# Hybrid layer: gated linear recurrence plus windowed attention, prompt and samples

A Trainium2 kernel in Tile, and a series of changes to it. Each change is traced through the code, then its result is given.

The kernel works through 4,096 prompt rows in eleven chunks, the first of 256 rows plus eight sample rows and the others of 384. Phase A normalises and transposes each chunk, projects it, applies a four-tap convolution and a gated recurrence, and writes half of `mix_d`. Phase B reloads the transposed input from `xT_d`, projects keys, values, queries and gates, and runs a 128-key window of attention block by block into the other half. A last loop multiplies `mix_d` by the output weights, normalises and adds the residual. Operands are split into high and low `F32R` parts so that several matmuls make one accurate product; tagged slots and tracked tile accesses order the engines and the DMAs.

## The inputs

The reference program's inputs, by name, type and shape:

~~~text
x_prompt: float32 [1, 4096, 1024]
x_sample: float32 [8, 1, 1024]
state_conv: float32 [1, 8, 3, 512]
state_rnn: float32 [1, 8, 512]
cache_k_win: float32 [1, 8, 128, 2, 64]
cache_v_win: float32 [1, 8, 128, 2, 64]
norm_pre: float32 [1, 1024]
norm_post: float32 [1, 1024]
w_in: float32 [1, 1024, 2304]
conv_w: float32 [1, 4, 512]
conv_b: float32 [1, 512]
w_gate_a: float32 [1, 8, 64, 64]
b_gate_a: float32 [1, 512]
w_gate_x: float32 [1, 8, 64, 64]
b_gate_x: float32 [1, 512]
lru_lambda: float32 [1, 512]
attn_sinks: float32 [1, 8]
rel_bias: float32 [32, 8]
w_out: float32 [1, 1024, 1024]
~~~

## The kernel

This version passes the check below.

~~~python
import math
from contextlib import ExitStack
import concourse.bass as bass
import concourse.tile as tile
from concourse import mybir
from concourse.masks import make_identity
from concourse._compat import with_exitstack
F32 = mybir.dt.float32
F32R = mybir.dt.float32r
U8 = mybir.dt.uint8
AF = mybir.ActivationFunctionType
ALU = mybir.AluOpType
P = 128
D = 1024
KD = D // P
DR = 512
HD = 64
NH = 8
EPS = 1e-6
BIG = 1e30
NSAMP = 8
SEQ = 4096
FIRST = 256
STEP = 384
def chunk_list():
    out = [(0, FIRST, NSAMP)]
    t = FIRST
    while t < SEQ:
        n = min(STEP, SEQ - t)
        out.append((t, n, 0))
        t += n
    return out
@with_exitstack
def hymba_kernel(ctx: ExitStack, tc: tile.TileContext, ins, outs):
    nc = tc.nc
    (x_p, x_s, st_conv, st_rnn, ck, cv, norm_pre, norm_post, w_in, conv_w, conv_b,
     w_ga, b_ga, w_gx, b_gx, lam, sinks, rel_bias, w_out, onehot) = ins
    (y_p, y_s, o_convp, o_rnnp, o_kp, o_vp, o_convs, o_rnns, o_ks, o_vs) = outs
    x_p = x_p.rearrange("b s d -> (b s) d")
    y_p = y_p.rearrange("b s d -> (b s) d")
    x_s = x_s.rearrange("b s d -> (b s) d")
    y_s = y_s.rearrange("b s d -> (b s) d")
    w_in_v = w_in[0].rearrange("(k p) e -> p k e", p=P)
    w_out_v = w_out[0].rearrange("(e p) d -> p e d", p=P)
    chunks = chunk_list()
    NCH = len(chunks)
    act = nc.scalar.activation
    const = ctx.enter_context(tc.tile_pool(name="const", bufs=1))
    wpool = ctx.enter_context(tc.tile_pool(name="wpool", bufs=8))
    xpool = ctx.enter_context(tc.tile_pool(name="xpool", bufs=10))
    stage = ctx.enter_context(tc.tile_pool(name="stage", bufs=2))
    dram = ctx.enter_context(tc.tile_pool(name="dram", bufs=1, space=bass.MemoryType.DRAM))
    pcms = [tc.tile_pool(name=n, bufs=1, space=bass.MemoryType.PSUM) for n in ("psa0", "psa1", "psa2")]
    ps = [c.__enter__() for c in pcms]
    def ps_mm(n):
        if phase[0] == "A":
            return ps[0].tile([P, 512], F32, tag="mm", name=n, bufs=4)
        return ps[2].tile([P, 512], F32, tag="mm", name=n, bufs=2)
    def ps_s(n):
        if phase[0] == "A":
            return ps[1].tile([P, 1024], F32, tag="s", name=n, bufs=1)
        return ps[0].tile([P, 1024], F32, tag="s", name=n, bufs=2)
    def ps_t(n):
        if phase[0] == "A":
            return ps[2].tile([P, 512], F32, tag="t", name=n, bufs=2)
        return ps[1].tile([P, 512], F32, tag="t", name=n, bufs=1)
    def ps_v(n):
        if phase[0] == "A":
            return ps_t(n)
        return ps[1].tile([P, 512], F32, tag="v", name=n, bufs=1)
    phase = ["A"]
    xT_d = [dram.tile([P, KD, n + s], F32, name=f"xT_d{i}") for i, (_, n, s) in enumerate(chunks)]
    mix_d = [dram.tile([P, KD, n + s], F32, name=f"mix_d{i}") for i, (_, n, s) in enumerate(chunks)]
    rb_d = dram.tile([NH, 256], F32, name="rb_d")
    ident = const.tile([P, P], F32, name="ident")
    make_identity(nc, ident)
    def load_w(src, n, pool, bufs=None):
        ws = stage.tile([P, KD, P], F32, tag="ws", name=f"ws_{n}")
        nc.sync.dma_start(ws, src)
        wh = pool.tile([P, KD, P], F32R, tag="wh", name=f"wh_{n}", bufs=bufs)
        wl = pool.tile([P, KD, P], F32R, tag="wl", name=f"wl_{n}", bufs=bufs)
        act(wh, ws, AF.Copy)
        nc.vector.tensor_sub(wl, ws, wh)
        return wh, wl
    def load_w_in(m, pool=None, bufs=None):
        return load_w(w_in_v[:, :, m * P:(m + 1) * P], f"in{m}", pool or wpool, bufs)
    def load_w_out(e):
        return load_w(w_out_v[:, e, :].rearrange("p (k c) -> p k c", c=P), f"out{e}", wpool)
    def mm3(out, wh, wl, xh, xl, first, last):
        nc.tensor.matmul(out, wh, xh, start=first, stop=False)
        nc.tensor.matmul(out, wh, xl, start=False, stop=False)
        nc.tensor.matmul(out, wl, xh, start=False, stop=last)
    def project(w, xs, W, n):
        pm = ps_mm(n)
        for k in range(KD):
            mm3(pm[:, :W], w[0][:, k, :], w[1][:, k, :], xs[0][k], xs[1][k], k == 0, k == KD - 1)
        return pm
    mhalf = const.tile([P, 1], F32, name="mhalf")
    nc.vector.memset(mhalf, -0.5)
    def rstd(pool, ss, rows, n):
        rs = pool.tile([P, 1], F32, tag="rs", name=f"rs_{n}", bufs=4)
        nc.vector.tensor_scalar(ss[:rows], ss[:rows], EPS, None, op0=ALU.add)
        nc.gpsimd.tensor_tensor(rs[:rows], ss[:rows], mhalf[:rows], op=ALU.pow)
        return rs
    def load_A(pool, ci):
        t0, npt, ns = chunks[ci]
        tiles = [(x_p[t0 + i * P:t0 + (i + 1) * P, :], P, i * P) for i in range(npt // P)]
        if ns:
            tiles.append((x_s, ns, npt))
        xn = []
        for j, (src, rows, off) in enumerate(tiles):
            xs = pool.tile([P, D], F32, tag="xs", name=f"xs_{ci}_{j}", bufs=4)
            nc.sync.dma_start(xs[:rows], src)
            sq = pool.tile([P, D], mybir.dt.bfloat16, tag="sq", name=f"sq_{ci}_{j}", bufs=1)
            ss = pool.tile([P, 1], F32, tag="ss", name=f"ss_{ci}_{j}", bufs=4)
            act(sq[:rows], xs[:rows], AF.Square, scale=1.0 / 32.0, accum_out=ss[:rows])
            rs = rstd(pool, ss, rows, f"{ci}_{j}")
            nc.gpsimd.tensor_scalar(xs[:rows], xs[:rows], rs[:rows], 1.0, op0=ALU.mult, op1=ALU.mult)
            xn.append((xs, rows, off))
        return xn
    def prep_A(ci, xn):
        t0, npt, ns = chunks[ci]
        W = npt + ns
        xh, xl = [], []
        for k in range(KD):
            pt = (ps_t if k % 2 else ps_v)(f"pt_{ci}_{k}")
            for xs, rows, off in xn:
                nc.tensor.transpose(pt[:, off:off + rows], xs[:rows, k * P:(k + 1) * P], ident[:rows, :rows])
            xt = stage.tile([P, STEP], F32, tag="xf", name=f"xt_{ci}_{k}", bufs=4)
            act(xt[:, :W], pt[:, :W], AF.Copy, scale=gpre[:, k:k + 1])
            nc.sync.dma_start(xT_d[ci][:, k, :], xt[:, :W])
            h, l = split_x(xt[:, :W], W, f"{ci}_{k}")
            xh.append(h)
            xl.append(l)
        return xh, xl
    def split_x(src, W, n, on_act=False):
        h = xpool.tile([P, STEP], F32R, tag="xh", name=f"xh_{n}")
        l = xpool.tile([P, STEP], F32R, tag="xl", name=f"xl_{n}")
        if on_act:
            act(h[:, :W], src, AF.Copy)
        else:
            nc.vector.tensor_copy(h[:, :W], src)
        nc.vector.tensor_sub(l[:, :W], src, h[:, :W])
        return h[:, :W], l[:, :W]
    cms = [tc.tile_pool(name=n, bufs=1) for n in ("pa_late", "pa", "prep")]
    pal, pa, prep = [c.__enter__() for c in cms]
    xn = load_A(prep, 0)
    def project2(w1, w2, xs, W, n):
        p1, p2 = ps_mm(n + "_1"), ps_mm(n + "_2")
        for k in range(KD):
            for pm, w in ((p1, w1), (p2, w2)):
                mm3(pm[:, :W], w[0][:, k, :], w[1][:, k, :], xs[0][k], xs[1][k], k == 0, k == KD - 1)
        return p1, p2
    grow = stage.tile([KD, P], F32, tag="xf", name="grow", bufs=4)
    nc.sync.dma_start(grow, norm_pre.rearrange("o (k p) -> (o k) p", p=P))
    cp0 = ps_t("cp0")
    nc.tensor.transpose(cp0[:, 0:KD], grow, ident[:KD, :KD])
    gpre = const.tile([P, KD], F32, name="gpre")
    nc.vector.tensor_copy(gpre, cp0[:, 0:KD])
    AORDER = (0, 4, 1, 5, 2, 6, 3, 7)
    wA = {m: load_w_in(m) for m in AORDER[:2]}
    xA = prep_A(0, xn)
    crow = stage.tile([32, P], F32, tag="xf", name="crow", bufs=4)
    nc.sync.dma_start(crow[0:16, :], conv_w.rearrange("o t (c p) -> (o t c) p", p=P))
    nc.sync.dma_start(crow[16:20, :], conv_b.rearrange("o (c p) -> (o c) p", p=P))
    nc.sync.dma_start(crow[20:24, :], b_ga.rearrange("o (c p) -> (o c) p", p=P))
    bgx_v = b_gx.rearrange("o (c h p) -> (o c) h p", h=2, p=HD)
    for half in range(2):
        nc.sync.dma_start(crow[24:28, half * HD:(half + 1) * HD], bgx_v[:, 1 - half, :])
    nc.sync.dma_start(crow[28:32, :], lam.rearrange("o (c p) -> (o c) p", p=P))
    cp = ps_t("cp")
    nc.tensor.transpose(cp[:, 0:32], crow, ident[:32, :32])
    cT = const.tile([P, 32], F32, name="cT")
    nc.vector.tensor_copy(cT, cp[:, 0:32])
    cw = cT[:, 0:16].rearrange("p (t c) -> p t c", c=4)
    cb = cT[:, 16:20]
    lamT = cT[:, 28:32]
    hba = const.tile([P, 4], F32, name="hba")
    hbx = const.tile([P, 4], F32, name="hbx")
    nc.vector.tensor_scalar(hba, cT[:, 20:24], 0.5, None, op0=ALU.mult)
    nc.vector.tensor_scalar(hbx, cT[:, 24:28], 0.5, None, op0=ALU.mult)
    sp2 = const.tile([P, 4], F32, name="sp2")
    sp4n = const.tile([P, 4], F32, name="sp4n")
    spt = prep.tile([P, 20, 4], F32, name="spt")
    spp = [spt[:, k] for k in range(20)]
    nl = spp.pop()
    nc.vector.tensor_scalar(nl, lamT, -1.0, None, op0=ALU.mult)
    al = spp.pop()
    nc.vector.tensor_tensor(al, lamT, nl, op=ALU.max)
    u = spp.pop()
    act(u, al, AF.Exp, scale=-1.0)
    z = spp.pop()
    nc.vector.tensor_scalar(z, u, 2.0, None, op0=ALU.add)
    rz = spp.pop()
    nc.vector.reciprocal(rz, z)
    zz = spp.pop()
    nc.vector.tensor_mul(zz, u, rz)
    z2 = spp.pop()
    nc.vector.tensor_mul(z2, zz, zz)
    q = spp.pop()
    nc.vector.tensor_scalar(q, z2, 1.0 / 15.0, None, op0=ALU.mult)
    for j, c in enumerate((13.0, 11.0, 9.0, 7.0, 5.0, 3.0)):
        qn = spp.pop()
        nc.vector.scalar_tensor_tensor(qn, q, 1.0 / c, z2, op0=ALU.add, op1=ALU.mult)
        q = qn
    at = spp.pop()
    nc.vector.scalar_tensor_tensor(at, q, 1.0, zz, op0=ALU.add, op1=ALU.mult)
    rl = spp.pop()
    nc.vector.tensor_scalar(rl, nl, 0.0, None, op0=ALU.max)
    sp = spp.pop()
    nc.vector.scalar_tensor_tensor(sp, at, 2.0, rl, op0=ALU.mult, op1=ALU.add)
    nc.vector.tensor_scalar(sp2, sp, 2.0, None, op0=ALU.mult)
    nc.vector.tensor_scalar(sp4n, sp, -4.0, None, op0=ALU.mult)
    hprev = [None] * 4
    xrprev = [None] * 4
    lo, hi = slice(0, HD), slice(HD, P)
    def proj_A(pool, ci, c, ws, xs):
        t0, npt, ns = chunks[ci]
        W = npt + ns
        pm, pmg = project2(ws[c], ws[4 + c], xs, W, f"pr_{ci}_{c}")
        xr = pool.tile([P, STEP + 4], F32, tag="xr", name=f"xr_{ci}_{c}", bufs=3)
        if ci:
            nc.gpsimd.tensor_copy(xr[:, 0:3], xrprev[c])
        else:
            nc.gpsimd.memset(xr[:, 0:3], 0.0)
        act(xr[:, 3:3 + W], pm[:, :W], AF.Copy)
        xrprev[c] = const.tile([P, 3], F32, tag=f"xh{c}", name=f"xh_{ci}_{c}", bufs=2)
        nc.gpsimd.tensor_copy(xrprev[c], xr[:, npt:npt + 3])
        xc = pool.tile([P, STEP], F32, tag="xc", name=f"xc_{ci}_{c}", bufs=3)
        nc.gpsimd.tensor_scalar(xc[:, :npt], xr[:, 0:npt], cw[:, 0, c:c + 1], cb[:, c:c + 1],
                                op0=ALU.mult, op1=ALU.add)
        for t in range(1, 4):
            nc.vector.scalar_tensor_tensor(xc[:, :npt], xr[:, t:t + npt], cw[:, t, c:c + 1], xc[:, :npt],
                                           op0=ALU.mult, op1=ALU.add)
        if ns:
            o = xc[:, npt:W]
            act(o, scT[:, c, 0, :], AF.Identity, scale=cw[:, 0, c:c + 1], bias=cb[:, c:c + 1])
            for t in range(1, 4):
                src = scT[:, c, t, :] if t < 3 else xr[:, 3 + npt:3 + W]
                nc.vector.scalar_tensor_tensor(o, src, cw[:, t, c:c + 1], o, op0=ALU.mult, op1=ALU.add)
            nc.gpsimd.tensor_copy(xrs[:, c, :], xr[:, 3 + npt:3 + W])
        xk = pool.tile([P, 2, STEP], F32R, tag="xk", name=f"xk_{ci}_{c}", bufs=2)
        nc.vector.tensor_copy(xk[lo, 0, :W], xc[lo, :W])
        nc.vector.tensor_copy(xk[hi, 1, :W], xc[hi, :W])
        nc.vector.tensor_sub(xk[hi, 0, :W], xc[lo, :W], xk[lo, 0, :W])
        nc.vector.tensor_sub(xk[lo, 1, :W], xc[hi, :W], xk[hi, 1, :W])
        pm = pmg
        th = pool.tile([P, STEP], F32, tag="thg", name=f"thg_{ci}_{c}", bufs=2)
        act(th[:, :W], pm[:, :W], AF.Tanh, scale=0.5)
        sg = pal.tile([P, STEP], F32, tag="sg", name=f"sg_{ci}_{c}", bufs=5)
        nc.vector.scalar_tensor_tensor(sg[:, :W], th[:, :W], 1.0, pm[:, :W], op0=ALU.add, op1=ALU.mult)
        return xc, xk, sg
    def rnn_A(pool, ci, c, uu, xc, xk, sg):
        t0, npt, ns = chunks[ci]
        W = npt + ns
        pg = ps_s(f"gt_{ci}_{c}")
        for par in range(2):
            o = pg[:, par * 512:par * 512 + W]
            nc.tensor.matmul(o, gwh[:, 2 * c + par, :], xk[:, par, :W], start=True, stop=False)
            nc.tensor.matmul(o, gwl[:, 2 * c + par, :], xk[:, par, :W], start=False, stop=True)
        def wt(tag, bufs=2, pool=pool):
            return pool.tile([P, STEP], F32, tag=tag, name=f"{tag}_{ci}_{c}", bufs=bufs)[:, :W]
        thr, thi = wt("thr"), wt("thi", 5, pal)
        act(thr[lo], pg[lo, 0:W], AF.Tanh, scale=0.5, bias=hba[lo, c:c + 1])
        act(thr[hi], pg[hi, 512:512 + W], AF.Tanh, scale=0.5, bias=hba[hi, c:c + 1])
        act(thi[lo], pg[hi, 0:W], AF.Tanh, scale=0.5, bias=hbx[hi, c:c + 1])
        act(thi[hi], pg[lo, 512:512 + W], AF.Tanh, scale=0.5, bias=hbx[lo, c:c + 1])
        tt, aa = wt("tt"), wt("aa", 5, pal)
        act(tt, thr, AF.Tanh, scale=sp2[:, c:c + 1], bias=sp2[:, c:c + 1])
        act(thr, thr, AF.Exp, scale=sp4n[:, c:c + 1], bias=sp4n[:, c:c + 1])
        nc.vector.scalar_tensor_tensor(thr, thr, 1.0, tt, op0=ALU.add, op1=ALU.mult)
        nc.gpsimd.tensor_scalar(aa, thr, -1.0, 1.0, op0=ALU.mult, op1=ALU.add)
        nc.vector.scalar_tensor_tensor(uu[:, c, :W], thr, 2.0, thr, op0=ALU.subtract, op1=ALU.mult)
        nc.vector.scalar_tensor_tensor(thi, thi, 1.0, xc[:, :W], op0=ALU.add, op1=ALU.mult)
        return aa, thi, sg
    def scan_A(pool, ci, uu, parts):
        t0, npt, ns = chunks[ci]
        W = npt + ns
        act(uu[:, :, :W], uu[:, :, :W], AF.Sqrt, scale=-0.25)
        for c, (aa, ix, sg) in enumerate(parts):
            nc.gpsimd.tensor_mul(ix, ix, uu[:, c, :W])
            hh = pal.tile([P, STEP], F32, tag="hh", name=f"hh_{ci}_{c}", bufs=4)
            nc.vector.tensor_tensor_scan(hh[:, :npt], aa[:, :npt], ix[:, :npt], hprev[c] if ci else 0.0,
                                         op0=ALU.mult, op1=ALU.add)
            hprev[c] = const.tile([P, 1], F32, tag=f"hl{c}", name=f"hl_{ci}_{c}", bufs=2)
            nc.gpsimd.tensor_copy(hprev[c], hh[:, npt - 1:npt])
            if ns:
                o = hh[:, npt:W]
                nc.vector.tensor_mul(o, aa[:, npt:W], h0T[:, c, :])
                nc.vector.tensor_add(o, o, ix[:, npt:W])
                nc.gpsimd.tensor_copy(hs[:, c, :], o)
            nc.vector.scalar_tensor_tensor(hh[:, :W], hh[:, :W], 0.5, sg[:, :W], op0=ALU.mult, op1=ALU.mult)
            nc.sync.dma_start(mix_d[ci][:, c, :], hh[:, :W])
    xrs = const.tile([P, 4, NSAMP], F32, name="xrs")
    hs = const.tile([P, 4, NSAMP], F32, name="hs")
    scT = const.tile([P, 4, 3, NSAMP], F32, name="scT")
    h0T = const.tile([P, 4, NSAMP], F32, name="h0T")
    qz = const.tile([P, NSAMP, NH], F32, name="qz")
    ksT = const.tile([P, NSAMP], F32, name="ksT")
    vsT = const.tile([P, NSAMP], F32, name="vsT")
    sgS = const.tile([P, 4, NSAMP], F32, name="sgS")
    bneg = const.tile([P, NH, 130], F32, name="bneg")
    msk = const.tile([P, P], U8, name="msk")
    big = const.tile([P, 1], F32, name="big")
    bs = const.tile([NH, P], F32, name="bs")
    sk8 = const.tile([NH, 1], F32, name="sk8")
    def setup_bias(pool):
        oh = pool.tile([32, 256], F32, tag="misc", name="oh", bufs=1)
        nc.sync.dma_start(oh, onehot)
        rb = pool.tile([32, NH], F32, name="rb")
        nc.sync.dma_start(rb, rel_bias)
        nc.sync.dma_start(sk8, sinks.rearrange("o h -> h o"))
        pr = ps_t("pr_bias")
        nc.tensor.matmul(pr[:NH, 0:256], rb, oh, start=True, stop=True)
        rn = pool.tile([NH, 256], F32, tag="misc", name="rn", bufs=1)
        nc.vector.tensor_scalar(rn, pr[:NH, 0:256], -1.0, None, op0=ALU.mult)
        nc.vector.tensor_copy(bs, pr[:NH, 0:P])
        nc.sync.dma_start(rb_d, rn)
        r0 = rb_d[:, :]
        rev = stage.tile([P, NH, P], F32, tag="ws", name="rev")
        nc.sync.dma_start(rev, bass.AP(tensor=r0.tensor, offset=r0.offset, ap=[[1, P], [256, NH], [1, P]]))
        anti = pool.tile([P, P], F32, tag="misc", name="anti", bufs=1)
        nc.gpsimd.memset(anti, 1.0)
        nc.gpsimd.affine_select(anti, anti, pattern=[[1, P]], compare_op=ALU.is_equal, fill=0.0, base=1 - P,
                                channel_multiplier=1)
        for half in range(2):
            pr2 = ps_t(f"pr_rev{half}")
            nc.tensor.matmul(pr2, anti, rev[:, 4 * half:4 * half + 4, :].rearrange("p h k -> p (h k)"),
                             start=True, stop=True)
            nc.vector.tensor_copy(bneg[:, 4 * half:4 * half + 4, 0:P], pr2.rearrange("p (h k) -> p h k", k=P))
        skb = pool.tile([P, NH], F32, name="skb")
        nc.sync.dma_start(skb, sinks.broadcast_to([P, NH]))
        nc.vector.tensor_scalar(bneg[:, :, P:P + 1], skb.rearrange("p (h o) -> p h o", o=1), -1.0, None, op0=ALU.mult)
        upper = pool.tile([P, P], F32, tag="misc", name="upper", bufs=1)
        nc.gpsimd.memset(upper, 1.0)
        nc.gpsimd.affine_select(upper, upper, pattern=[[1, P]], compare_op=ALU.is_gt, fill=0.0, base=0,
                                channel_multiplier=-1)
        nc.vector.tensor_copy(msk, upper)
        nc.gpsimd.memset(big, BIG)
        nc.gpsimd.memset(qz, 0.0)
    wB = {}
    gwh = pa.tile([P, 8, P], F32R, name="gwh")
    gwl = pa.tile([P, 8, P], F32R, name="gwl")
    for m in AORDER[2:5]:
        wA[m] = load_w_in(m)
    gwf = stage.tile([P, 8, P], F32, tag="ws", name="gwf")
    for w, sw in ((w_ga, 0), (w_gx, 1)):
        wv = w[0].rearrange("(c two) i j -> two i c j", two=2)
        for par in range(2):
            col = HD * ((par + sw) % 2)
            for dup in range(2):
                nc.sync.dma_start(gwf[dup * HD:(dup + 1) * HD, par::2, col:col + HD], wv[par])
    act(gwh, gwf, AF.Copy)
    nc.vector.tensor_sub(gwl, gwf, gwh)
    scr = pa.tile([32, DR], F32, tag="misc", name="scr", bufs=1)
    nc.sync.dma_start(scr[0:24], st_conv.rearrange("o b t c -> (o b t) c"))
    nc.sync.dma_start(scr[24:32], st_rnn.rearrange("o b c -> (o b) c"))
    sps = ps_t("sps")
    for c in range(4):
        nc.tensor.transpose(sps[:, c * 32:(c + 1) * 32], scr[:, c * P:(c + 1) * P], ident[:32, :32])
    spv = sps[:, 0:128].rearrange("p (c f) -> p c f", f=32)
    for c in range(4):
        nc.vector.tensor_copy(scT[:, c], spv[:, c, 0:24].rearrange("p (b t) -> p t b", t=3))
    nc.vector.tensor_copy(h0T, spv[:, :, 24:32])
    for m in AORDER[5:]:
        wA[m] = load_w_in(m)
    for ci in range(NCH):
        uu = pal.tile([P, 4, STEP], F32, tag="uu", name=f"uu_{ci}", bufs=1)
        parts = []
        for c in range(4):
            r = proj_A(pa, ci, c, wA, xA)
            if c == 2 and ci + 1 < NCH:
                xn = load_A(prep, ci + 1)
            if c == 3 and ci + 1 < NCH:
                xA = prep_A(ci + 1, xn)
            parts.append(rnn_A(pa, ci, c, uu, *r))
        scan_A(pa, ci, uu, parts)
        if ci == 1:
            setup_bias(pa)
    for c in reversed(cms):
        c.__exit__(None, None, None)
    def put_rows(views, rows, dst, n):
        pt = ps_t(f"pr_{n}")
        for c, v in enumerate(views):
            nc.tensor.transpose(pt[:rows, c * P:(c + 1) * P], v, ident)
        sb = stage.tile([P, 512], F32, tag="ws", name=f"rows_{n}")
        nc.vector.tensor_copy(sb[:rows], pt[:rows])
        nc.sync.dma_start(dst, sb[:rows])
    def put_states():
        put_rows([xrprev[c] for c in range(4)], 3, o_convp[0, 0], "convp")
        put_rows([hprev[c] for c in range(4)], 1, o_rnnp[0], "rnnp")
        put_rows([xrs[:, c] for c in range(4)], NSAMP, o_convs[0, :, 2, :], "convs")
        put_rows([hs[:, c] for c in range(4)], NSAMP, o_rnns[0], "rnns")
        nc.sync.dma_start(o_convs[0, :, 0:2, :], st_conv[0, :, 1:3, :])
    def split_k(src, W, out, kv):
        r = slice(kv * HD, (kv + 1) * HD)
        for d in (lo, hi):
            act(out[d, kv, 0, P:P + W], src[r, :W], AF.Copy, scale=-0.125)
        for d in (lo, hi):
            nc.vector.scalar_tensor_tensor(out[d, kv, 1, P:P + W], src[r, :W], -0.125, out[r, kv, 0, P:P + W],
                                           op0=ALU.mult, op1=ALU.subtract)
    def prep_B(ci, src, on_act=False):
        t0, npt, ns = chunks[ci]
        W = npt + ns
        xh, xl = [], []
        for k in range(KD):
            xf = stage.tile([P, STEP], F32, tag="xf", name=f"xf_{src.name}_{k}", bufs=4)
            nc.sync.dma_start(xf[:, :W], src[:, k, :])
            h, l = split_x(xf[:, :W], W, f"{src.name}_{k}", on_act)
            xh.append(h)
            xl.append(l)
        return xh, xl
    kprev = [None, None]
    def proj_B(pool, ci, ws, xs):
        t0, npt, ns = chunks[ci]
        W = npt + ns
        nb = npt // P
        last = ci == NCH - 1
        kt = pb1.tile([P, 2, 2, P + STEP], F32R, tag="kt", name=f"kt_{ci}", bufs=2)
        if ci:
            pk, pn = kprev
            nc.vector.tensor_copy(kt[:, :, :, 0:P], pk[:, :, :, pn:pn + P])
        kprev[:] = [kt, npt]
        pm = project(ws[12], xs, W, f"pk_{ci}")
        for kv in range(2):
            split_k(pm, npt, kt, kv)
        if ns:
            nc.vector.tensor_copy(ksT, pm[:, npt:W])
        if last:
            kl = pbl.tile([P, 2 * P], F32, tag="sh", name="kl", bufs=2)[:, :P]
            act(kl, pm[:, npt - P:npt], AF.Copy)
            pt = ps_t("pt_kl")
            nc.tensor.transpose(pt[:, 0:P], kl, ident)
            kr = pbl.tile([P, 2 * P], F32, tag="sh", name="kr", bufs=2)[:, :P]
            nc.vector.tensor_copy(kr, pt[:, 0:P])
            nc.sync.dma_start(o_kp.rearrange("o b j v d -> (o b j) (v d)"), kr)
        pm = project(ws[13], xs, W, f"pv_{ci}")
        vt = pb1.tile([P, STEP], F32, tag="vt", name=f"vt_{ci}", bufs=1)
        act(vt[:, :W], pm[:, :W], AF.Copy)
        if ns:
            nc.vector.tensor_copy(vsT, vt[:, npt:W])
        pv = ps_v(f"pvt_{ci}")
        for b in range(nb):
            nc.tensor.transpose(pv[:, b * P:(b + 1) * P], vt[:, b * P:(b + 1) * P], ident)
        vs = [pool.tile([P, 2, 2, HD], F32R, tag="vs", name=f"vs_{ci}_{b}", bufs=6) for b in range(nb)]
        pvv = pv[:, 0:nb * P].rearrange("p (b v d) -> p b v d", v=2, d=HD)
        for b in range(nb):
            act(vs[b][:, :, 0, :], pvv[:, b], AF.Copy, scale=0.5)
            nc.vector.scalar_tensor_tensor(vs[b][:, :, 1, :], pvv[:, b], 0.5, vs[b][:, :, 0, :],
                                           op0=ALU.mult, op1=ALU.subtract)
        if last:
            vr = pbl.tile([P, 2 * P], F32, tag="sh", name="vr", bufs=2)[:, :P]
            act(vr, pv[:, (nb - 1) * P:nb * P], AF.Copy)
            nc.sync.dma_start(o_vp.rearrange("o b j v d -> (o b j) (v d)"), vr)
        qs = []
        for c in range(4):
            pm = project(ws[8 + c], xs, W, f"pq_{ci}_{c}")
            sq = pool.tile([P, 2, STEP], F32R, tag="sq", name=f"sq_{ci}_{c}", bufs=4)
            act(sq[lo, 0, :npt], pm[lo, :npt], AF.Copy)
            act(sq[hi, 1, :npt], pm[hi, :npt], AF.Copy)
            nc.vector.tensor_sub(sq[hi, 0, :npt], pm[lo, :npt], sq[lo, 0, :npt])
            nc.vector.tensor_sub(sq[lo, 1, :npt], pm[hi, :npt], sq[hi, 1, :npt])
            if ns:
                kv = c // 2
                for par in range(2):
                    act(qz[kv * HD:(kv + 1) * HD, :, 2 * c + par], pm[par * HD:(par + 1) * HD, npt:W], AF.Copy,
                        scale=0.125)
            qs.append(sq)
        sgs = []
        for c in range(4):
            pm = project(ws[14 + c], xs, W, f"pga_{ci}_{c}")
            th = pbl.tile([P, STEP], F32, tag="thb", name=f"thb_{ci}_{c}", bufs=1)
            act(th[:, :W], pm[:, :W], AF.Tanh, scale=0.5)
            if c % 2 == 0:
                sgs.append(pbl.tile([P, 2, STEP], F32, tag="sgb", name=f"sgb_{ci}_{c}", bufs=3))
            nc.vector.scalar_tensor_tensor(sgs[-1][:, c % 2, :W], th[:, :W], 1.0, pm[:, :W], op0=ALU.add, op1=ALU.mult)
            if ns:
                nc.vector.tensor_copy(sgS[:, c], sgs[-1][:, c % 2, npt:W])
        return kt, vs, qs, sgs
    vprev = [None]
    def attend(pool, ci, kt, vs, qs, sgs):
        t0, npt, ns = chunks[ci]
        nb = npt // P
        for kv in range(2):
            mx = pbl.tile([P, 2, STEP], F32, tag="mxb", name=f"mxb_{ci}_{kv}", bufs=2)
            for b in range(nb):
                n = f"{ci}_{kv}_{b}"
                first = ci == 0 and b == 0
                S = ps_s(f"S_{n}").rearrange("p (h k) -> p h k", h=4)
                kr = slice(P, 2 * P) if first else slice(b * P, b * P + 2 * P)
                for g in range(4):
                    c, par = kv * 2 + g // 2, g % 2
                    o = S[:, g, P:2 * P] if first else S[:, g, :]
                    qa = qs[c][:, par, b * P:(b + 1) * P]
                    nc.tensor.matmul(o, qa, kt[:, kv, 0, kr], start=True, stop=False)
                    nc.tensor.matmul(o, qa, kt[:, kv, 1, kr], start=False, stop=True)
                tt = pool.tile([P, 4, 130], F32, tag="tt", name=f"tt_{n}", bufs=3)
                nc.gpsimd.memset(tt[:, :, P:P + 1], 0.0)
                act(tt[:, :, 0:P], S[:, :, P:2 * P], AF.Copy)
                mb = msk.rearrange("p (o k) -> p o k", o=1).broadcast_to([P, 4, P])
                if first:
                    dat = big.rearrange("p (o k) -> p o k", o=1).broadcast_to([P, 4, P])
                else:
                    dat = S[:, :, 0:P]
                nc.vector.copy_predicated(tt[:, :, 0:P], mb, dat)
                nm = pool.tile([P, 4], F32, tag="nm", name=f"nm_{n}", bufs=4)
                for g in range(4):
                    nc.vector.tensor_tensor_reduce(tt[:, g, 0:P + 1], tt[:, g, 0:P + 1],
                                                   bneg[:, kv * 4 + g, 0:P + 1], op0=ALU.add, op1=ALU.min,
                                                   scale=1.0, scalar=3.0e38, accum_out=nm[:, g:g + 1])
                sm = pool.tile([P, 4], F32, tag="sm", name=f"sm_{n}", bufs=4)
                for g in range(4):
                    act(tt[:, g, 0:P + 1], tt[:, g, 0:P + 1], AF.Exp, scale=-1.0, bias=nm[:, g:g + 1],
                        accum_out=sm[:, g:g + 1])
                ri = pool.tile([P, 4], F32, tag="ri", name=f"ri_{n}", bufs=4)
                nc.vector.reciprocal(ri, sm)
                pp = tt[:, :, 0:P]
                nc.vector.tensor_mul(pp, pp, ri.rearrange("p (h o) -> p h o", o=1).broadcast_to([P, 4, P]))
                pt = ps_t(f"pT_{n}")
                for g in range(4):
                    nc.tensor.transpose(pt[:, g * P:(g + 1) * P], pp[:, g, :], ident)
                ph = pool.tile([P, 4, P], F32R, tag="ph", name=f"ph_{n}", bufs=1)
                pl = pool.tile([P, 4, P], F32R, tag="pl", name=f"pl_{n}", bufs=1)
                phs, pls = ph.rearrange("p h k -> p (h k)"), pl.rearrange("p h k -> p (h k)")
                act(phs, pt, AF.Copy)
                nc.vector.tensor_sub(pls, pt, phs)
                po = ps_v(f"po_{n}")
                if first:
                    for i, w in enumerate((ph, pl)):
                        nc.tensor.matmul(po, vs[b][:, kv].rearrange("p l d -> p (l d)"),
                                         w.rearrange("p h k -> p (h k)"), start=i == 0, stop=i == 1)
                else:
                    vp = vs[b - 1][:, kv] if b else vprev[0][:, kv]
                    vx = pool.tile([P, 3, 2, HD], F32R, tag="vx", name=f"vx_{n}", bufs=2)
                    nc.gpsimd.tensor_copy(vx[lo, 0], vs[b][lo, kv])
                    nc.gpsimd.tensor_copy(vx[hi, 0], vp[hi])
                    for r in (lo, hi):
                        nc.gpsimd.tensor_copy(vx[r, 1], vp[lo])
                        nc.gpsimd.tensor_copy(vx[r, 2], vp[hi])
                    p2 = pool.tile([P, 4, P], F32R, tag="p2", name=f"p2_{n}", bufs=1)
                    for r, ro in ((lo, hi), (hi, lo)):
                        for src, dst in ((ph, p2[r, :, r]), (pl, p2[ro, :, r])):
                            nc.gpsimd.affine_select(dst, src[r, :, r], pattern=[[0, 4], [-1, HD]],
                                                    compare_op=ALU.is_gt, fill=0.0, base=0, channel_multiplier=1)
                            nc.gpsimd.affine_select(src[r, :, r], src[r, :, r], pattern=[[0, 4], [1, HD]],
                                                    compare_op=ALU.is_ge, fill=0.0, base=0, channel_multiplier=-1)
                    pog = po.rearrange("p (h k) -> p h k", k=P)
                    for r, vm, v2 in ((lo, vx[:, 0], vx[:, 1]), (hi, vs[b][:, kv], vx[:, 2])):
                        for i, (w, v) in enumerate(((ph, vm), (pl, vm), (p2, v2))):
                            nc.tensor.matmul(pog[:, :, r], v.rearrange("p l d -> p (l d)"), w[:, :, r],
                                             start=i == 0, stop=i == 2)
                pov = po.rearrange("p (c two k) -> p two c k", two=2, k=P)
                sh = pbl.tile([P, 2, P], F32, tag="sh", name=f"sh_{n}", bufs=2)
                act(sh[lo], pov[hi, 0], AF.Copy)
                act(sh[hi], pov[lo, 1], AF.Copy)
                oo = mx[:, :, b * P:(b + 1) * P]
                nc.vector.tensor_add(oo[lo], pov[lo, 0], sh[lo])
                nc.vector.tensor_add(oo[hi], pov[hi, 1], sh[hi])
                nc.gpsimd.tensor_mul(oo, oo, sgs[kv][:, :, b * P:(b + 1) * P])
            nc.sync.dma_start(mix_d[ci][:, 4 + 2 * kv:6 + 2 * kv, 0:npt], mx[:, :, 0:npt])
        vprev[0] = vs[nb - 1]
    def attend_sample(pool):
        def window(new, cache, dst, n):
            pr = ps_t(f"pr_{n}")
            nc.tensor.transpose(pr[:NSAMP, 0:P], new, ident)
            row = pool.tile([NSAMP, P], F32, tag="row", name=f"row_{n}", bufs=2)
            nc.vector.tensor_copy(row, pr[:NSAMP, 0:P])
            win = stage.tile([P, NSAMP, P], F32, tag="ws", name=f"win_{n}")
            nc.sync.dma_start(win[0:P - 1], cache[0].rearrange("b j v d -> j b (v d)")[1:P])
            nc.sync.dma_start(win[P - 1:P], row)
            nc.sync.dma_start(dst[0].rearrange("b j v d -> j b (v d)"), win)
            return win
        kw = window(ksT, ck, o_ks, "k")
        kT = stage.tile([P, NSAMP, P], F32, tag="ws", name="kT_s")
        for half in range(2):
            pt = ps_t(f"ptk_{half}")
            for b in range(4):
                nc.tensor.transpose(pt[:, b * P:(b + 1) * P], kw[:, half * 4 + b, :], ident)
            nc.vector.tensor_copy(kT[:, half * 4:half * 4 + 4].rearrange("p b k -> p (b k)"), pt)
        vw = window(vsT, cv, o_vs, "v")
        S = ps_s("S_samp")[:NH].rearrange("p (b k) -> p b k", k=P)
        for b in range(NSAMP):
            nc.tensor.matmul(S[:, b, :], qz[:, b, :], kT[:, b, :], start=True, stop=True)
        T = stage.tile([P, NSAMP, P], F32, tag="ws", name="T_s")[:NH]
        nc.vector.tensor_tensor(T, S, bs.rearrange("p (o k) -> p o k", o=1).broadcast_to([NH, NSAMP, P]), op=ALU.add)
        m = pool.tile([NH, 4, NSAMP], F32, name="m_s")
        nc.vector.tensor_reduce(m[:, 0], T, axis=mybir.AxisListType.X, op=ALU.max)
        nc.vector.tensor_scalar(m[:, 1], m[:, 0], sk8, None, op0=ALU.max)
        nc.vector.tensor_sub(T, T, m[:, 1].rearrange("p (b o) -> p b o", o=1).broadcast_to([NH, NSAMP, P]))
        act(T, T, AF.Exp)
        nc.vector.tensor_reduce(m[:, 2], T, axis=mybir.AxisListType.X, op=ALU.add)
        act(m[:, 3], m[:, 1], AF.Exp, scale=-1.0, bias=sk8)
        nc.vector.tensor_add(m[:, 2], m[:, 2], m[:, 3])
        nc.vector.reciprocal(m[:, 0], m[:, 2])
        nc.vector.tensor_mul(T, T, m[:, 0].rearrange("p (b o) -> p b o", o=1).broadcast_to([NH, NSAMP, P]))
        pt = ps_t("pt_s")
        for b in range(NSAMP):
            nc.tensor.transpose(pt[:, b * NH:(b + 1) * NH], T[:, b, :], ident[:NH, :NH])
        PT = pool.tile([P, NSAMP, NH], F32, name="PT_s")
        nc.vector.tensor_copy(PT.rearrange("p b h -> p (b h)"), pt[:, 0:NSAMP * NH])
        po = ps_v("po_s")
        for b in range(NSAMP):
            nc.tensor.matmul(po[:, b * NH:(b + 1) * NH], vw[:, b, :], PT[:, b, :], start=True, stop=True)
        pov = po[:, 0:NSAMP * NH].rearrange("p (b c two) -> p two c b", c=4, two=2)
        at = pool.tile([P, 4, NSAMP], F32, name="at_s")
        for par in range(2):
            for kv in range(2):
                act(at[par * HD:(par + 1) * HD, 2 * kv:2 * kv + 2, :],
                    pov[kv * HD:(kv + 1) * HD, par, 2 * kv:2 * kv + 2, :], AF.Copy)
        nc.vector.scalar_tensor_tensor(at, at, 0.5, sgS, op0=ALU.mult, op1=ALU.mult)
        nc.sync.dma_start(mix_d[0][:, 4:8, FIRST:FIRST + NSAMP], at)
    gpost = const.tile([P, D], F32, name="gpost")
    nc.sync.dma_start(gpost, norm_post.broadcast_to([P, D]))
    for c in reversed(pcms):
        c.__exit__(None, None, None)
    phase[0] = "B"
    pcms = [tc.tile_pool(name=n, bufs=1, space=bass.MemoryType.PSUM) for n in ("psb0", "psb1", "psb2")]
    ps[:] = [c.__enter__() for c in pcms]
    cms = [tc.tile_pool(name=n, bufs=1) for n in ("pb_late", "pb", "pb1")]
    pbl, pb, pb1 = [c.__enter__() for c in cms]
    xB = prep_B(0, xT_d[0])
    for m in (12, 13, 8, 9, 10, 11, 14, 15):
        wB[m] = load_w_in(m)
    for m in (16, 17):
        wB[m] = load_w_in(m, pbl, 2)
    for ci in range(NCH):
        r = proj_B(pb, ci, wB, xB)
        if ci + 1 < NCH:
            xB = prep_B(ci + 1, xT_d[ci + 1])
        attend(pb, ci, *r)
        if ci == 0:
            attend_sample(pb)
        if ci == 1:
            put_states()
    for c in reversed(cms):
        c.__exit__(None, None, None)
    wC = [load_w_out(e) for e in range(8)]
    for ci in range(NCH):
        t0, npt, ns = chunks[ci]
        mh, ml = prep_B(ci, mix_d[ci], True)
        tiles = [(x_p[t0 + i * P:t0 + (i + 1) * P, :], y_p[t0 + i * P:t0 + (i + 1) * P, :], P, i * P)
                 for i in range(npt // P)]
        if ns:
            tiles.append((x_s, y_s, ns, npt))
        for j, (xsrc, ydst, rows, off) in enumerate(tiles):
            n = f"{ci}_{j}"
            xr = stage.tile([P, D], F32, tag="ws", name=f"xr2_{n}")[:rows]
            nc.sync.dma_start(xr, xsrc)
            po = ps_s(f"out_{n}")[:rows]
            ss = const.tile([P, 2], F32, tag="ssc", name=f"ssc_{n}", bufs=4)
            halves = [slice(0, 512), slice(512, 1024)]
            for e in range(8):
                a, b = mh[e][:, off:off + rows], ml[e][:, off:off + rows]
                for half, sl in enumerate(halves):
                    wh = wC[e][0][:, half * 4:half * 4 + 4, :].rearrange("p k c -> p (k c)")
                    wl = wC[e][1][:, half * 4:half * 4 + 4, :].rearrange("p k c -> p (k c)")
                    nc.tensor.matmul(po[:, sl], a, wh, start=e == 0, stop=False)
                    nc.tensor.matmul(po[:, sl], a, wl, start=False, stop=False)
                    nc.tensor.matmul(po[:, sl], b, wh, start=False, stop=e == 7)
            for half, sl in enumerate(halves):
                sq = stage.tile([P, 512], mybir.dt.bfloat16, tag="sqc", name=f"sqc_{n}_{half}", bufs=1)
                act(sq[:rows], po[:, sl], AF.Square, scale=1.0 / 32.0, accum_out=ss[:rows, half:half + 1])
            nc.vector.tensor_add(ss[:rows, 0:1], ss[:rows, 0:1], ss[:rows, 1:2])
            rs = rstd(const, ss[:, 0:1], rows, f"c{n}")
            for sl in halves:
                nc.vector.scalar_tensor_tensor(po[:, sl], po[:, sl], rs[:rows], gpost[:rows, sl],
                                               op0=ALU.mult, op1=ALU.mult)
                nc.vector.tensor_add(xr[:, sl], po[:, sl], xr[:, sl])
            nc.sync.dma_start(ydst, xr)
    for c in reversed(pcms):
        c.__exit__(None, None, None)
_INS = ['x_prompt', 'x_sample', 'state_conv', 'state_rnn', 'cache_k_win', 'cache_v_win', 'norm_pre', 'norm_post',
        'w_in', 'conv_w', 'conv_b', 'w_gate_a', 'b_gate_a', 'w_gate_x', 'b_gate_x', 'lru_lambda', 'attn_sinks',
        'rel_bias', 'w_out']
_OUTS = [((1, 4096, 1024), 'float32'), ((8, 1, 1024), 'float32'), ((1, 1, 3, 512), 'float32'), ((1, 1, 512), 'float32'),
         ((1, 1, 128, 2, 64), 'float32'), ((1, 1, 128, 2, 64), 'float32'), ((1, 8, 3, 512), 'float32'),
         ((1, 8, 512), 'float32'), ((1, 8, 128, 2, 64), 'float32'), ((1, 8, 128, 2, 64), 'float32')]
def _bucket_table():
    import numpy as np
    d = np.arange(128)
    df = np.maximum(d, 1).astype(np.float32)
    large = 16 + (np.log(df / np.float32(16)) / np.float32(math.log(8.0)) * np.float32(16)).astype(np.int32)
    b = np.where(d < 16, d, np.minimum(large, 31))
    n = (127 - np.arange(256)) % 128
    return (b[n][None, :] == np.arange(32)[:, None]).astype(np.float32)
def build(nc, arrays):
    args = []
    for name in _INS + ['onehot']:
        a = arrays[f"in_{name}_dram"]
        args.append(nc.dram_tensor(f"in_{name}_dram", a.shape, mybir.dt.from_np(a.dtype), kind="ExternalInput").ap())
    res = []
    for i, (shape, dtype) in enumerate(_OUTS):
        res.append(nc.dram_tensor(f"out_{i}_dram", shape, F32, kind="ExternalOutput").ap())
    with tile.TileContext(nc, schedule_with_timeline_sim=True) as tc:
        hymba_kernel(tc, args, res)
def kernel(**inputs):
    import numpy as np
    import concourse.bacc as bacc
    from concourse.bass_utils import run_bass_kernel_spmd
    nc = bacc.Bacc("TRN2", target_bir_lowering=False, num_devices=1)
    arrays = {f"in_{name}_dram": np.ascontiguousarray(inputs[name]) for name in _INS}
    arrays["in_onehot_dram"] = _bucket_table()
    build(nc, arrays)
    r = run_bass_kernel_spmd(nc, [arrays], core_ids=[0])
    return tuple(r.results[0][f"out_{i}_dram"] for i in range(len(_OUTS)))
~~~

## The check

Each version is built for the chip and then run in the instruction-level simulator with its race detector on. The run must end, and the outputs must be finite and agree with the reference within bounds. A version can fail by a data race (a PSUM bank conflict among them), a semaphore race, a deadlock, NaN or inf, wrong values, a read of memory that it has not written, or a refusal by the build. The simulator fills memory that was never written with NaN and refuses most reads of bytes that still belong to an earlier tile. Tile gives a tile its slot at its first write; tiles of one tag take their slots in the order in which the code first writes them, while other ready work may be reordered; a deadlock over slots is found when the kernel is built.

## Change 1, to the kernel above

~~~diff
--- before.py
+++ after.py
@@ -609,8 +609,6 @@
                     pov[kv * HD:(kv + 1) * HD, par, 2 * kv:2 * kv + 2, :], AF.Copy)
         nc.vector.scalar_tensor_tensor(at, at, 0.5, sgS, op0=ALU.mult, op1=ALU.mult)
         nc.sync.dma_start(mix_d[0][:, 4:8, FIRST:FIRST + NSAMP], at)
-    gpost = const.tile([P, D], F32, name="gpost")
-    nc.sync.dma_start(gpost, norm_post.broadcast_to([P, D]))
     for c in reversed(pcms):
         c.__exit__(None, None, None)
     phase[0] = "B"
@@ -632,8 +630,8 @@
             attend_sample(pb)
         if ci == 1:
             put_states()
-    for c in reversed(cms):
-        c.__exit__(None, None, None)
+    gpost = pb1.tile([P, D], F32, tag="kt", name="gpost", bufs=2)
+    nc.sync.dma_start(gpost, norm_post.broadcast_to([P, D]))
     wC = [load_w_out(e) for e in range(8)]
     for ci in range(NCH):
         t0, npt, ns = chunks[ci]
@@ -641,33 +639,70 @@
         tiles = [(x_p[t0 + i * P:t0 + (i + 1) * P, :], y_p[t0 + i * P:t0 + (i + 1) * P, :], P, i * P)
                  for i in range(npt // P)]
         if ns:
-            tiles.append((x_s, y_s, ns, npt))
+            both = pbl.tile([P, 8, 40], F32R, tag="thb", name="both", bufs=1)
+            zero = pbl.tile([P, 8, 24], F32, tag="sh", name="zero", bufs=2)
+            nc.gpsimd.memset(zero, 0.0)
+            nc.vector.tensor_copy(both[:, :, 8:32], zero)
+            for e in range(8):
+                nc.vector.tensor_copy(both[:, e, 0:8], mh[e][:, npt:npt + ns])
+                nc.vector.tensor_copy(both[:, e, 32:40], ml[e][:, npt:npt + ns])
+        if ci == 1:
+            tiles.insert(1, (x_s, y_s, NSAMP, 0))
         for j, (xsrc, ydst, rows, off) in enumerate(tiles):
             n = f"{ci}_{j}"
+            final = ci == NCH - 1 and j == len(tiles) - 1
             xr = stage.tile([P, D], F32, tag="ws", name=f"xr2_{n}")[:rows]
             nc.sync.dma_start(xr, xsrc)
-            po = ps_s(f"out_{n}")[:rows]
-            ss = const.tile([P, 2], F32, tag="ssc", name=f"ssc_{n}", bufs=4)
-            halves = [slice(0, 512), slice(512, 1024)]
-            for e in range(8):
+            if final:
+                cuts = [(0, 512), (512, 768), (768, D)]
+                po = [f(f"out_{n}_{i}") for i, f in enumerate((ps_mm, ps_t, ps_v))]
+            else:
+                cuts = [(0, 512), (512, D)]
+                po = ps_s(f"out_{n}")
+                po = [po[:, 0:512], po[:, 512:D]]
+            po = [p[:, 0:c[1] - c[0]] for p, c in zip(po, cuts)]
+            ss = const.tile([P, 3], F32, tag="ssc", name=f"ssc_{n}", bufs=4)
+            def product(e, p, c):
+                wh, wl = [w.rearrange("p k c -> p (k c)")[:, c[0]:c[1]] for w in wC[e]]
+                st, sp = e == 0, e == 7
+                if rows < P:
+                    nc.tensor.matmul(p[:40], both[:, e, :], wh, start=st, stop=False)
+                    nc.tensor.matmul(p[:40], both[:, e, :], wl, start=False, stop=sp)
+                    return
                 a, b = mh[e][:, off:off + rows], ml[e][:, off:off + rows]
-                for half, sl in enumerate(halves):
-                    wh = wC[e][0][:, half * 4:half * 4 + 4, :].rearrange("p k c -> p (k c)")
-                    wl = wC[e][1][:, half * 4:half * 4 + 4, :].rearrange("p k c -> p (k c)")
-                    nc.tensor.matmul(po[:, sl], a, wh, start=e == 0, stop=False)
-                    nc.tensor.matmul(po[:, sl], a, wl, start=False, stop=False)
-                    nc.tensor.matmul(po[:, sl], b, wh, start=False, stop=e == 7)
-            for half, sl in enumerate(halves):
-                sq = stage.tile([P, 512], mybir.dt.bfloat16, tag="sqc", name=f"sqc_{n}_{half}", bufs=1)
-                act(sq[:rows], po[:, sl], AF.Square, scale=1.0 / 32.0, accum_out=ss[:rows, half:half + 1])
-            nc.vector.tensor_add(ss[:rows, 0:1], ss[:rows, 0:1], ss[:rows, 1:2])
+                nc.tensor.matmul(p, a, wh, start=st, stop=False)
+                nc.tensor.matmul(p, a, wl, start=False, stop=False)
+                nc.tensor.matmul(p, b, wh, start=False, stop=sp)
+            if final:
+                for p, c in zip(po, cuts):
+                    for e in range(8):
+                        product(e, p, c)
+            else:
+                for e in range(8):
+                    for p, c in zip(po, cuts):
+                        product(e, p, c)
+            if rows < P:
+                for i, p in enumerate(po):
+                    low = pbl.tile([NSAMP, 512], F32, tag="sgb", name=f"low_{i}", bufs=3)
+                    act(low, p[32:40], AF.Copy)
+                    nc.vector.tensor_add(p[:rows], p[:rows], low)
+            for i, (p, c) in enumerate(zip(po, cuts)):
+                sq = stage.tile([P, 512], mybir.dt.bfloat16, tag="sqc", name=f"sqc_{n}_{i}", bufs=1)
+                act(sq[:rows, :c[1] - c[0]], p[:rows], AF.Square, scale=1.0 / 32.0, accum_out=ss[:rows, i:i + 1])
+                nc.vector.tensor_mul(p[:rows], p[:rows], gpost[:rows, c[0]:c[1]])
+            for i in range(1, len(cuts)):
+                nc.vector.tensor_add(ss[:rows, 0:1], ss[:rows, 0:1], ss[:rows, i:i + 1])
             rs = rstd(const, ss[:, 0:1], rows, f"c{n}")
-            for sl in halves:
-                nc.vector.scalar_tensor_tensor(po[:, sl], po[:, sl], rs[:rows], gpost[:rows, sl],
-                                               op0=ALU.mult, op1=ALU.mult)
-                nc.vector.tensor_add(xr[:, sl], po[:, sl], xr[:, sl])
-            nc.sync.dma_start(ydst, xr)
+            for p, c in zip(po, cuts):
+                o = xr[:, c[0]:c[1]]
+                nc.vector.scalar_tensor_tensor(o, p[:rows], rs[:rows], o, op0=ALU.mult, op1=ALU.add)
+                if final:
+                    nc.sync.dma_start(ydst[:, c[0]:c[1]], o)
+            if not final:
+                nc.sync.dma_start(ydst, xr)
     for c in reversed(pcms):
+        c.__exit__(None, None, None)
+    for c in reversed(cms):
         c.__exit__(None, None, None)
 _INS = ['x_prompt', 'x_sample', 'state_conv', 'state_rnn', 'cache_k_win', 'cache_v_win', 'norm_pre', 'norm_post',
         'w_in', 'conv_w', 'conv_b', 'w_gate_a', 'b_gate_a', 'w_gate_x', 'b_gate_x', 'lru_lambda', 'attn_sinks',
~~~

The change computes the sample rows' output from one 40-row operand during the second chunk, splits the last tile into three PSUM tiles, and keeps the attention pools open so `gpost`, `both`, `zero` and `low` reuse their tags. Two things are to be checked: whether each borrowed slot is large enough and free of its earlier tile, and whether rows 0–7 plus 32–39 of the product give the full sum.

A `kt` slot holds `[P, 2, 2, P + STEP]`, 8,192 bytes per partition, and `gpost` needs 4,096. It follows eleven `kt` tiles, and chunk 9's `kt` is last read by its own matmuls and by the copy into chunk 10's `kt`, all earlier in the code. `both` needs 1,280 of the 1,536 bytes in `thb`, `zero` 768 of 1,024 in `sh`, and each `low` 2,048 of 3,072 in `sgb`. The attention readers of these tags also precede the new first writes, so every slot is large enough and comes free.

`both` takes columns 0:8 from `mh`, 8:32 from `zero` and 32:40 from `ml`, so all 40 are written. Its matmuls with `wh` and `wl` leave the high part times both weights in rows 0–7, and the low part times both in rows 32–39. `act(low, p[32:40], AF.Copy)` moves the latter to partitions 0–7, and `tensor_add` completes the sum. The two halves lie in different banks, so neither `start=st` clears the other's bits.

Verdict: it passes the check.

Result: the version passed the check.

## Change 2, on top of change 1

~~~diff
--- before.py
+++ after.py
@@ -494,6 +494,14 @@
                     qa = qs[c][:, par, b * P:(b + 1) * P]
                     nc.tensor.matmul(o, qa, kt[:, kv, 0, kr], start=True, stop=False)
                     nc.tensor.matmul(o, qa, kt[:, kv, 1, kr], start=False, stop=True)
+                if not first:
+                    vp = vs[b - 1][:, kv] if b else vprev[0][:, kv]
+                    vx = pool.tile([P, 3, 2, HD], F32R, tag="vx", name=f"vx_{n}", bufs=2)
+                    act(vx[lo, 0], vs[b][lo, kv], AF.Copy)
+                    act(vx[hi, 0], vp[hi], AF.Copy)
+                    for r in (lo, hi):
+                        act(vx[r, 1], vp[lo], AF.Copy)
+                        act(vx[r, 2], vp[hi], AF.Copy)
                 tt = pool.tile([P, 4, 130], F32, tag="tt", name=f"tt_{n}", bufs=3)
                 nc.gpsimd.memset(tt[:, :, P:P + 1], 0.0)
                 act(tt[:, :, 0:P], S[:, :, P:2 * P], AF.Copy)
@@ -519,7 +527,7 @@
                 pt = ps_t(f"pT_{n}")
                 for g in range(4):
                     nc.tensor.transpose(pt[:, g * P:(g + 1) * P], pp[:, g, :], ident)
-                ph = pool.tile([P, 4, P], F32R, tag="ph", name=f"ph_{n}", bufs=1)
+                ph = pool.tile([P, 4, P], F32R, tag="ph", name=f"ph_{n}", bufs=2)
                 pl = pool.tile([P, 4, P], F32R, tag="pl", name=f"pl_{n}", bufs=1)
                 phs, pls = ph.rearrange("p h k -> p (h k)"), pl.rearrange("p h k -> p (h k)")
                 act(phs, pt, AF.Copy)
@@ -530,16 +538,10 @@
                         nc.tensor.matmul(po, vs[b][:, kv].rearrange("p l d -> p (l d)"),
                                          w.rearrange("p h k -> p (h k)"), start=i == 0, stop=i == 1)
                 else:
-                    vp = vs[b - 1][:, kv] if b else vprev[0][:, kv]
-                    vx = pool.tile([P, 3, 2, HD], F32R, tag="vx", name=f"vx_{n}", bufs=2)
-                    nc.gpsimd.tensor_copy(vx[lo, 0], vs[b][lo, kv])
-                    nc.gpsimd.tensor_copy(vx[hi, 0], vp[hi])
-                    for r in (lo, hi):
-                        nc.gpsimd.tensor_copy(vx[r, 1], vp[lo])
-                        nc.gpsimd.tensor_copy(vx[r, 2], vp[hi])
                     p2 = pool.tile([P, 4, P], F32R, tag="p2", name=f"p2_{n}", bufs=1)
-                    for r, ro in ((lo, hi), (hi, lo)):
-                        for src, dst in ((ph, p2[r, :, r]), (pl, p2[ro, :, r])):
+                    for src in (ph, pl):
+                        for r, ro in ((lo, hi), (hi, lo)):
+                            dst = p2[r if src is ph else ro, :, r]
                             nc.gpsimd.affine_select(dst, src[r, :, r], pattern=[[0, 4], [-1, HD]],
                                                     compare_op=ALU.is_gt, fill=0.0, base=0, channel_multiplier=1)
                             nc.gpsimd.affine_select(src[r, :, r], src[r, :, r], pattern=[[0, 4], [1, HD]],
~~~

The change builds `vx` on the scalar engine before the softmax instead of on GpSimd after it, gives `ph` two slots, and runs all of `ph`'s selects before `pl`'s. Two things are to be checked: whether every `p2` block is copied from `ph` or `pl` before that source is masked in place, and whether the earlier first write of `vx` finds a free slot among its two.

The loop takes `src` as `ph`, then `pl`, with `r, ro` as `(lo, hi)` and `(hi, lo)`. `dst` is `p2[r, :, r]` for `ph` and `p2[ro, :, r]` for `pl`, which names the four quarters of `p2` once each. In every pass the `is_gt` select reads `src[r, :, r]` before the `is_ge` select rewrites that quarter, and no other pass touches it. Each `p2` quarter is therefore copied from unmasked values.

`vx` has `bufs=2` and one tile per non-first block. Six scalar-engine copies fill plane 0 in two halves and planes 1 and 2 on both halves, from `vs` tiles written in `proj_B`. The tile two blocks later needs this one's release, and its last reader is the matmul of `p2` with `vx[:, 2]`. That matmul stands earlier in the code and depends on no later `vx`, so a slot always comes free.

The second `ph` slot costs 2,048 bytes. With `gpost` inside `kt`, the open pools total 210,400 of about 212,800 usable bytes per partition.

Verdict: it passes the check.

Result: the version passed the check.

## Change 3, on top of change 2

~~~diff
--- before.py
+++ after.py
@@ -611,6 +611,8 @@
                     pov[kv * HD:(kv + 1) * HD, par, 2 * kv:2 * kv + 2, :], AF.Copy)
         nc.vector.scalar_tensor_tensor(at, at, 0.5, sgS, op0=ALU.mult, op1=ALU.mult)
         nc.sync.dma_start(mix_d[0][:, 4:8, FIRST:FIRST + NSAMP], at)
+    gpost = const.tile([P, D], F32, name="gpost")
+    nc.sync.dma_start(gpost, norm_post.broadcast_to([P, D]))
     for c in reversed(pcms):
         c.__exit__(None, None, None)
     phase[0] = "B"
~~~

The change adds a `const` tile named `gpost`, loaded from `norm_post` before the attention phase, while the later `gpost` in `pb1` remains. Two things are to be checked: whether SBUF holds the extra `const` tile together with the attention pools and the two-slot `ph`, and whether the output phase reads a fully loaded `gpost` after the name is bound again.

`const` stays open to the end of the kernel, so the new `[P, D]` tile holds 4,096 bytes per partition there through the attention phase. With small tiles counted at 32 bytes, `const` is 11,776, `wpool` 65,536, `xpool` 30,720, `stage` 15,360, `pb_late` 35,328, and `pb` 37,856 including two `ph` slots of 2,048. Together they take 196,576 bytes.

The SBUF page of the Trainium skill gives 224 KiB per partition less 16 KiB of descriptor scratch, 212,992 bytes, so at most 16,416 remain. `cms` opens `pb_late`, `pb` and `pb1` in that order. `pb1` needs two `kt` slots of 8,192 bytes and one `vt` slot of 1,536, in all 17,920. The pool opened last does not fit, and the missing space exceeds 1,500 bytes.

The name itself does no harm: the output loop reads the `gpost` bound later in `pb1`, loaded in full by its own DMA, and nothing reads the `const` tile. The bytes alone decide, when `pb1` is placed.

Verdict: the build refuses it.

Result: the version was refused by the build.

~~~text
ValueError: Not enough space for pool "pb1" with 17.5 kb per partition, max_allocated=0 in MemoryType.SB. There was 15.875 kb per partition left
  Pool allocated at kernel.py:622
  line 742, in kernel: build(nc, arrays)
  line 734, in build: hymba_kernel(tc, args, res)
~~~

## Change 4, to the kernel above

~~~diff
--- before.py
+++ after.py
@@ -519,7 +519,7 @@
                 pt = ps_t(f"pT_{n}")
                 for g in range(4):
                     nc.tensor.transpose(pt[:, g * P:(g + 1) * P], pp[:, g, :], ident)
-                ph = pool.tile([P, 4, P], F32R, tag="ph", name=f"ph_{n}", bufs=1)
+                ph = pool.tile([P, 4, P], F32R, tag="ph", name=f"ph_{n}", bufs=2)
                 pl = pool.tile([P, 4, P], F32R, tag="pl", name=f"pl_{n}", bufs=1)
                 phs, pls = ph.rearrange("p h k -> p (h k)"), pl.rearrange("p h k -> p (h k)")
                 act(phs, pt, AF.Copy)
~~~

The change raises the `ph` tag in the attention loop from one slot to two and alters nothing else. Two things are to be checked: whether the second `ph` slot fits in SBUF with `const` still holding `gpost` and all attention pools open, and whether each block's selects and matmuls keep using their own `ph` while the next block's is written.

`ph` is `[P, 4, P]` in four-byte elements, 2,048 bytes per partition, and `bufs=2` reserves 4,096 in `pb`. With small tiles counted at 32 bytes, `pb` then comes to 37,856 bytes. `const` is 11,776, of which `gpost` is 4,096; `wpool` is 65,536, `xpool` 30,720, `stage` 15,360 and `pb_late` 35,328. These six pools are open together and take 196,576 bytes.

By the SBUF page of the Trainium skill, a partition has 224 KiB, of which 16 KiB is descriptor scratch. That leaves 212,992 bytes, and at most 16,416 after the six pools. `pb1` opens after `pb` and needs two `kt` slots of 8,192 and one `vt` slot of 1,536, which is 17,920. It cannot be placed.

The use of the slots is in order: each block's selects and matmuls name that block's own `ph`, and a third `ph` waits for the first one's release. The layout of SBUF is settled before any of that runs, and there `pb1` has no room.

Verdict: the build refuses it.

Result: the version was refused by the build.

~~~text
ValueError: Not enough space for pool "pb1" with 17.5 kb per partition, max_allocated=0 in MemoryType.SB. There was 15.875 kb per partition left
  Pool allocated at kernel.py:620
  line 703, in kernel: build(nc, arrays)
  line 695, in build: hymba_kernel(tc, args, res)
~~~
